# A change to a kernel

A Trainium2 kernel in raw Bass. Each change is traced through the code before it is run; then its result is given, and at the end why.

## The inputs

From the reference program:

~~~python
D_MODEL = 1024
BATCH = 1
SEQ = 256
DEPTH = 1
N_META = 16
BLOCK_Q = 128
EPS = 1e-6
MLA_HEADS = 8
MLA_Q_RANK = 256
MLA_KV_RANK = 256
MLA_NOPE_DIM = 64
MLA_ROPE_DIM = 32
MLA_V_DIM = 64
MLA_QK_DIM = MLA_NOPE_DIM + MLA_ROPE_DIM
ROPE_THETA = 10000.0
DIFF_HEADS = 4
DIFF_HEAD_DIM = 64
DIFF_V_DIM = 2 * DIFF_HEAD_DIM
DIFF_QK_WIDTH = DIFF_HEADS * 2 * DIFF_HEAD_DIM
DIFF_V_WIDTH = DIFF_HEADS * DIFF_V_DIM
NUM_BUCKETS = 32
MAX_DISTANCE = 128
_S1 = MLA_Q_RANK
_S2 = _S1 + MLA_KV_RANK
_S3 = _S2 + MLA_ROPE_DIM
_S4 = _S3 + DIFF_QK_WIDTH
_S5 = _S4 + DIFF_QK_WIDTH
IN_WIDTH = _S5 + DIFF_V_WIDTH
IN_SPLITS = (_S1, _S2, _S3, _S4, _S5)
MIX_WIDTH = MLA_HEADS * MLA_V_DIM + DIFF_V_WIDTH
PEER_HEADS = 8
PEER_N_KEYS = 128
PEER_N_EXPERTS = PEER_N_KEYS * PEER_N_KEYS
PEER_TOPK = 16
PEER_QUERY_DIM = 256
PEER_SUBKEY_DIM = PEER_QUERY_DIM // 2
PEER_CHUNK = 128
N_ATTN_HEADS = 8
HEAD_DIM = 64
ATTN_WIDTH = N_ATTN_HEADS * HEAD_DIM
N_CONV_GROUPS = 8
CONV_GROUP_DIM = 64
def setup_inputs(seed=0):
    out = dict(first_inputs(seed))
    for name, value in second_inputs(seed + 1).items():
        if name != "x":
            out[name + "_2"] = value
    return out
def setup_inputs(seed=0):
    import zlib
    import numpy as np
    out = dict(_drawn_inputs(seed))
    spreads = {}
    factors = {'mla_q_norm': 6.59,
     'mla_kv_norm': 6.169,
     'mla_qk_norm_q': 6.63,
     'mla_qk_norm_k': 6.446,
     'diff_q_norm': 2.882,
     'diff_k_norm': 3.148,
     'diff_subln': 7.587,
     'b_ada_2': 2.935,
     'norm1_g_2': 8.0,
     'norm2_g_2': 8.0,
     'b_merge_2': 22.513,
     'norm3_g_2': 64.0,
     'final_g_2': 7.941,
     'ffn_norm': 3.338,
     'w_attn_out_2': 3.8}
    for name, (base, spread) in spreads.items():
        noise = np.random.default_rng([zlib.crc32(name.encode()), seed]).standard_normal(out[name].shape)
        drawn = base * np.exp(spread * noise) if base else spread * noise
        out[name] = __import__('jax').numpy.asarray(drawn.astype(out[name].dtype))
    for name, factor in factors.items():
        out[name] = (out[name] * factor).astype(out[name].dtype)
    return out
~~~

## The kernel

This version passes the check below. Parts that the changes do not touch are left out, as marked.

~~~python
import math
from contextlib import ExitStack
import numpy as np
import concourse.bass as bass
from concourse import mybir
F32 = mybir.dt.float32
F32R = mybir.dt.float32r
U32 = mybir.dt.uint32
BF16 = mybir.dt.bfloat16
ACT = mybir.ActivationFunctionType
ALU = mybir.AluOpType
AX = mybir.AxisListType.X
P = 128
D = 1024
KD = D // P
SEQ, META = 256, 16
KEYS = META + SEQ
ROWS = (P, P, META)
COL0 = (META, META + P, 0)
QT = 2
EPS = 1e-6
NEG = -1e30
MH, MQR, MKVR, NOPE, ROPE, MV = 8, 256, 256, 64, 32, 64
QK = NOPE + ROPE
HALF = ROPE // 2
DH, DD = 4, 64
# ... lines 27 to 29 left out
C_C, C_ROPE = 0, MQR + MKVR
C_DQ = C_ROPE + ROPE
C_DK = C_DQ + DH * 2 * DD
C_DV = C_DK + DH * 2 * DD
IN_W = C_DV + DH * DV
PH, NK, TOPK, PQ = 8, 128, 16, 256
# ... lines 36 to 38 left out
FF = 2816
FT = FF // P
# ... lines 41 to 44 left out
        self.sem, self.sent = sem, 0
    def mark(self, ins):
        self.sent += 1
        ins.then_inc(self.sem, 1)
# ... lines 49 to 67 left out
def program(nc, t, out):
    ctx = ExitStack()
    with ctx:
        def sb(name, cols, dt=F32, rows=P):
            return ctx.enter_context(nc.sbuf_tensor(name, [rows, cols], dt))
        def sem(name):
            return ctx.enter_context(nc.semaphore(name))
        def signal(name):
            return Signal(sem(name))
        RING, SLOT = 6, 2048
# ... lines 78 to 81 left out
        ring = sb("ring", RING * SLOT)
        ring_at = nc.sbuf_base - 4 * RING * SLOT
        arena = sb("arena", 34848)
# ... lines 85 to 88 left out
        gains = sb("gains", P)[:]
# ... lines 90 to 94 left out
        def area(tensor, at, cols):
            assert at + cols <= tensor.shape[1]
            return tensor[:, at:at + cols]
        W0, W1, W2, WR = 0, 4096, 8192, 12288
        w_slot = [area(arena, o, 4096).rearrange("p (k n) -> p k n", k=KD) for o in (W0, W1, W2)]
# ... lines 100 to 102 left out
        dqT = area(arena, N0, DH * SEQ).rearrange("p (h n) -> p h n", h=DH)
        dkT = area(arena, N0 + DH * SEQ, DH * KEYS).rearrange("p (h n) -> p h n", h=DH)
        R0 = N0 + KD * KEYS
        pr = area(arena, R0, 3 * IN_W).rearrange("p (t n) -> p t n", t=3)
# ... lines 107 to 116 left out
        g_rope = area(arena, G0, 2 * ROPE).rearrange("p (w c) -> p w c", w=2)
        K0 = G0 + 2 * ROPE
        qT = area(arena, K0, MH * SEQ).rearrange("p (h n) -> p h n", h=MH)
# ... lines 120 to 134 stand in the diff
        Y0 = 4 * NM * KEYS
        pT = area(ring, Y0, 4 * 3 * P).rearrange("p (s b n) -> p s b n", s=4, b=3)
        y = area(ring, Y0 + 1536, QT * D).rearrange("p (t d) -> p t d", t=QT)
# ... lines 138 to 141 left out
        keysT = area(arena, R0 + 8192, 2 * PH * NK).rearrange("p (s n) -> p s n", s=2 * PH)
# ... lines 143 to 148 left out
        g_ffn = area(ring, 8960, D)
# ... lines 150 to 188 left out
        c_act = sb("c_act", KD)[:]
        mod = sb("mod", 3 * 2 * KD)[:].rearrange("p (s m k) -> p s m k", s=3, m=2)
        LATE = 27680
        ada_sum = [[area(arena, B0 + 7168, D), area(arena, B0 + 7168 + D, D), gate1]]
# ... lines 193 to 203 stand in the diff
        nrm = area(arena, 2048, QT * D).rearrange("p (t d) -> p t d", t=QT)
        silu = area(arena, 4096, 2 * SEQ).rearrange("p (b n) -> p b n", b=2)
# ... lines 206 to 209 left out
        at = [7680]
# ... lines 211 to 243 left out
        d_full, d_free = signal("d_full"), signal("d_free")
        a_full, a_free = signal("a_full"), signal("a_free")
        fill_dram = nc.dram_tensor("bias_by_distance", [4, KEYS + SEQ], F32, kind="Internal")
        SKEW = P * (KEYS + SEQ + 1)
        skew_dram = nc.dram_tensor("bias_by_distance_skewed", [DH, SKEW], F32, kind="Internal")
        onehot_dram = nc.inline_tensor(bucket_one_hot(), "bucket_one_hot")
        rope_dram = nc.inline_tensor(rope_table(), "rope_table")
        GAIN, n_gain = {}, 0
# ... lines 252 to 262 left out
        ld_c, ld_dk, ld_dq, ld_dv, ld_up, ld_wo = (sem(n) for n in ("ld_c", "ld_dk", "ld_dq", "ld_dv", "ld_up", "ld_wo"))
# ... lines 264 to 271 left out
        dk_ready, dq_ready = signal("dk_ready"), signal("dq_ready")
        head_ready = signal("head_ready")
        lam_sums, lam_exps = signal("lam_sums"), signal("lam_exps")
        stored = sem("stored")
# ... lines 276 to 282 stand in the diff
        mix_hi_ready, mix_lo_ready, conv_in = signal("mix_hi_ready"), signal("mix_lo_ready"), signal("conv_in")
        down_tile = signal("down_tile")
# ... lines 285 to 315 left out
        for i in range(len(STEPS) + 1):
# ... lines 317 to 320 left out
            if i >= 7:
                d_jobs.append(("wo", i - 7, 0))
            if i:
# ... lines 324 to 339 stand in the diff
            a_jobs += [("pq", 0, n), ("ps", 0, n)]
        a_jobs += [("ada", job) for job in ADA_JOBS]
        a_jobs += [("pq", 0, 2), ("pq", 0, 3), ("ps", 0, 2), ("ps", 0, 3)]
        a_jobs += [("hnT", 1, b) for b in range(2)]
        a_jobs += [("pq", 1, n) for n in range(4)] + [("ps", 1, n) for n in range(4)]
        d_at = {job: n for n, job in enumerate(d_jobs)}
        a_at = {job: n for n, job in enumerate(a_jobs)}
        def bank_of(job, at, lane):
            return lane[at[job] % LB]
        def open_bank(pe, job, at, lane, free):
            if at[job] >= LB:
                pe.wait_ge(free.sem, at[job] - LB + 1)
            return bank_of(job, at, lane)
        def full_bank(eng, job, at, lane, full):
            eng.wait_ge(full.sem, at[job] + 1)
# ... lines 355 to 367 stand in the diff
        FIRST = (0, 3 * BLOCKS + len(MIX))
        MIX0 = 3 * BLOCKS
# ... lines 370 to 415 left out
        def _(sp):
            for i, (dst, src) in enumerate(((hx[:, 0], t["x"][0, 0:P]), (hx[:, 1], t["x"][0, P:SEQ]), (hm, t["meta_tokens"]))):
                sp.dma_start(dst, src).then_inc(ld_x[i], 16)
            sp.wait_ge(consts.sem, 1)
            for name, n in gain_src:
                src = t[name].rearrange("a b -> (a b)") if len(t[name].shape) == 2 else t[name].rearrange("a b c -> (a b c)")
                sp.dma_start(gain_rows[GAIN[name]:GAIN[name] + n], src.rearrange("(k p) -> k p", p=P)).then_inc(ld_gain, 16)
            sp.dma_start(gain_rows[conv_row:conv_row + 12], t["conv_w_2"][0].rearrange("a (k p) -> (a k) p", p=P)).then_inc(ld_gain, 16)
            for name in ("diff_q_norm", "diff_k_norm"):
                for c in range(2):
                    sp.dma_start(gain_rows[GAIN[name]:GAIN[name] + 1, c * DD:(c + 1) * DD], t[name]).then_inc(ld_gain, 16)
            for name in ("mla_qk_norm_q", "mla_qk_norm_k"):
                sp.dma_start(gain_rows[GAIN[name]:GAIN[name] + 1, 0:NOPE], t[name][:, 0:NOPE]).then_inc(ld_gain, 16)
            sp.dma_start(onehot, onehot_dram.ap()).then_inc(ld_hot, 16)
            sp.dma_start(rel, t["rel_bias"]).then_inc(ld_hot, 16)
            for i in range(3):
                sp.dma_start(rope[0:ROWS[i], i], rope_dram.ap()[COL0[i]:COL0[i] + ROWS[i]]).then_inc(ld_small, 16)
            for i, name in enumerate(("diff_lambda_q1", "diff_lambda_k1", "diff_lambda_q2", "diff_lambda_k2")):
                sp.dma_start(lam_in[:, i], t[name].to_broadcast([P, DD])).then_inc(ld_small, 16)
            for i, name in enumerate(("mla_qk_norm_q", "mla_qk_norm_k")):
# ... lines 436 to 442 stand in the diff
            sp.dma_start(w_ukv, t["mla_w_ukv"][0].rearrange("(k p) n -> p k n", p=P)).then_inc(ld_up, 16)
            sp.wait_ge(a_full.sem, a_at["c", 2] + 1)
            sp.dma_start(w_slot[0], w_in[:, :, C_DV:C_DV + 512]).then_inc(ld_dv, 16)
# ... lines 446 to 448 left out
            sp.dma_start(bass.AP(skew_dram, 0, [[KEYS + SEQ + 1, P], [SKEW, DH], [1, KEYS + SEQ]]),
                         bass.AP(fill_dram, 0, [[0, P], [KEYS + SEQ, DH], [1, KEYS + SEQ]])).then_inc(st_skew, 16)
            sp.wait_ge(st_skew, 16)
            for tt in range(QT):
                src = bass.AP(skew_dram, SEQ - 1 - P * tt, [[KEYS + SEQ, P], [SKEW, DH], [1, KEYS]])
                sp.dma_start(bias[:, :, tt], src).then_inc(ld_bias, 16)
            w_out = t["w_out"][0].rearrange("(k p) n -> p k n", p=P)
            w_query = t["peer_w_query"][0].rearrange("(k p) n -> p k n", p=P)
            def load_query(n):
# ... lines 458 to 471 stand in the diff
            load_query(3)
            def ffn_loads(f):
                w_gu = t[f"ffn{f + 1}_w_gu_2"][0].rearrange("(k p) n -> p k n", p=P)
                w_down = t[f"ffn{f + 1}_w_down_2"][0].rearrange("(j p) n -> p j n", p=P)
                def block_loads(b, parity, waits):
                    for c in range(3):
# ... lines 478 to 480 left out
                        src = w_gu[:, :, bass.ds(b * 256 + c * FF, 256)] if c < 2 else w_down[:, bass.ds(b * 2, 2), :]
                        sp.dma_start(dst, src).then_inc(w_ld[slot], 16)
# ... lines 483 to 522 left out
            sp.dma_start(g_final, t["final_g_2"].unsqueeze(0).to_broadcast([P, D])).then_inc(ld_final, 16)
# ... lines 524 to 528 left out
        def _(pool):
            gp = nc.gpsimd
# ... lines 531 to 539 left out
            consts.step(pool, gp.memset(seen, 1.0))
            consts.step(pool, gp.affine_select(out=seen, in_=seen, compare_op=ALU.is_gt, fill=0.0, base=0,
                                               pattern=[[1, P]], channel_multiplier=-1))
# ... lines 543 to 564 stand in the diff
                                                       fill=NEG, base=META + P * tt, pattern=[[0, DH], [-1, KEYS]],
                                                       channel_multiplier=1))
            def final_scale(s):
                if s == 0:
                    pool.wait_ge(a_free.sem, a_at["ada", "columns"] + 1)
# ... lines 570 to 575 left out
            pool.wait_ge(d_full.sem, d_at["wo", 1, 1] + 1)
# ... lines 577 to 600 left out
        def _(sc_e):
            ac = nc.scalar
            def root(name, rows=P):
                k, cols, width = norm_at[name]
                sc_e.wait_ge(sums.sem, k + 1)
                roots.mark(ac.activation(rstd[0:rows, cols], stats[0:rows, cols], ACT.Sqrt, bias=eps[0:rows], scale=1.0 / width))
            def evac(job, pairs, scale=1.0):
                bank = full_bank(sc_e, job, a_at, lane_a, a_full)
                for dst, src in pairs(bank):
                    last = ac.activation(dst, src, ACT.Copy, scale=scale)
                a_free.mark(last)
            ac.dma_start(w_slot[0], t["w_in"][0].rearrange("(k p) n -> p k n", p=P)[:, :, C_C:C_C + 512]).then_inc(ld_c, 16)
# ... lines 613 to 619 left out
            for tt in range(3):
                evac(("rope", tt), lambda b: [(pr[0:ROWS[tt], tt, C_ROPE:C_ROPE + ROPE], b[0:ROWS[tt], 0:ROPE])])
            for tt in range(3):
# ... lines 623 to 633 stand in the diff
                        evac(("q", tt, n), lambda b: [(q_row[:, tt, n * 512:n * 512 + w], b[:, 0:w])])
                for n in range(2):
                    def kv(b):
                        b = b[0:ROWS[tt], :].rearrange("p (h c) -> p h c", h=4)
                        k4 = k_row[0:ROWS[tt], tt].rearrange("p (h c) -> p h c", h=MH)[:, 4 * n:4 * n + 4, 0:NOPE]
# ... lines 639 to 658 stand in the diff
                        evac(("qT", tt, n), lambda b: [(qT[0:QK, 4 * n:4 * n + 4, P * tt:P * tt + P],
                                                        b[0:QK, :].rearrange("p (h n) -> p h n", h=4))],
                             scale=gains[0:QK, GAIN["mla_qk_norm_q"]:GAIN["mla_qk_norm_q"] + 1])
                for n in range(2):
# ... lines 663 to 668 stand in the diff
                if i < len(STEPS):
# ... lines 670 to 672 left out
                    if i >= 2:
                        sc_e.wait_ge(a_full.sem, a_at["pT", i - 2, maps(STEPS[i - 2][1])[-1]] + 1)
                    for m in range(4):
                        last = ac.activation(pb[i % 2][:, m, 0:nk], sc[i % 2][:, m, 0:nk], ACT.Exp,
# ... lines 677 to 688 stand in the diff
                    for m in maps(g):
# ... lines 690 to 695 stand in the diff
                tt, h0, nh = PIECES[piece]
# ... lines 697 to 754 left out
            def u_high(s, tt):
                sc_e.wait_ge(mod_ready.sem, s + 1)
                turn, cols = QT * s + tt, slice(tt * P, (tt + 1) * P)
                def high(j, ready):
                    sc_e.wait_ge(ready.sem, 2 * turn + j % 2 + 1)
                    chunk = slice(2 * j, 2 * j + 2)
# ... lines 761 to 771 left out
            for group in range(QT * GROUPS):
# ... lines 773 to 785 left out
                if group == 5:
                    for n in range(4):
                        evac_query("ps", 1, n)
                    sc_e.wait_ge(a_free.sem, len(a_jobs))
# ... lines 790 to 875 left out
        def _(pe):
# ... lines 877 to 879 left out
            def a_bank(job):
                return open_bank(pe, job, a_at, lane_a, a_free)
            def flip(bank, at, src, rows, cols):
                return te.transpose(bank[0:cols, at:at + rows], src, ident[0:rows, 0:rows])
# ... lines 884 to 895 left out
            def chunk(name, rhs, width, tiles):
                for tt in tiles:
                    bank = a_bank((name, tt))
                    pe.wait_ge(d_free.sem, d_at["nT", tt, 1] + 1)
                    for k in range(KD):
                        last = te.matmul(bank[0:ROWS[tt], 0:width], nT[:, k, COL0[tt]:COL0[tt] + ROWS[tt]], rhs[:, k],
                                         start=(k == 0), stop=(k == KD - 1))
                    a_full.mark(last)
# ... lines 904 to 914 left out
            for tt in range(3):
                pe.wait_ge(c_row_ready.sem, tt + 1)
                bank = d_bank(("cT", tt))
# ... lines 918 to 927 stand in the diff
                    if tt < QT:
                        w = 512 if n == 0 else MH * QK - 512
                        bank = a_bank(("q", tt, n))
# ... lines 931 to 933 left out
                for n in range(2):
                    bank = a_bank(("kv", tt, n))
                    for k in range(2):
# ... lines 937 to 967 stand in the diff
                    for j in range(4):
                        last = flip(bank, j * P, y[:, tt, (4 * b + j) * P:(4 * b + j + 1) * P], P, P)
# ... lines 970 to 975 left out
            def turn_keys(n):
                pe.wait_ge(ld_keys, 16)
                bank = a_bank(("keysT", n))
                for j in range(4):
                    last = flip(bank, j * P, keys[:, 4 * n + j], P, P)
                a_full.mark(last)
# ... lines 982 to 993 left out
            def key_scores(tt, n):
                pe.wait_ge(a_free.sem, a_at["pq", tt, n] + 1)
# ... lines 996 to 998 left out
                a_full.mark(last)
            for i in range(len(STEPS) + 1):
# ... lines 1001 to 1008 stand in the diff
                            h = 4 * g + m
                            ins = te.matmul(bank[:, 0:nk], qT[0:QK, h, P * tt:P * tt + P], kT[0:QK, h, 0:nk], start=True, stop=True)
                        else:
# ... lines 1012 to 1017 stand in the diff
                if i == 7:
                    pe.wait_ge(ld_wo, 32)
# ... lines 1020 to 1027 stand in the diff
                        pe.wait_ge(p_ready.sem, i)
                    else:
                        pe.wait_ge(a_ready.sem, 2 * tt + g - 1)
                    for m in maps(g):
                        bank = a_bank(("pT", i - 1, m))
                        src = pb[(i - 1) % 2][:, m]
# ... lines 1034 to 1038 left out
                    for m in maps(g):
                        pe.wait_ge(a_free.sem, a_at["pT", i - 1, m] + 1)
# ... lines 1041 to 1048 left out
                        s = m
                        te.matmul(dst, pT[0:META, s, 0], v[0:META, 2, vc], start=True, stop=False)
# ... lines 1051 to 1056 stand in the diff
                        m, k = divmod(col, KD)
                        last = te.matmul(bank[:, col:col + 1], ada_sum[s][m][:, k * P:(k + 1) * P], ones[:, 0:1], start=True, stop=True)
# ... lines 1059 to 1063 left out
            pe.wait_ge(d_free.sem, d_at["hnT", 0, 1] + 1)
# ... lines 1065 to 1070 left out
            pe.wait_ge(d_free.sem, d_at["yT", 1, 1] + 1)
            for n in range(2):
                write_out(n, 1)
            pe.wait_ge(ada_used.sem, ada_count(0, False))
# ... lines 1075 to 1107 left out
            for group in range(QT * GROUPS):
                if group == GROUPS:
                    pe.wait_ge(a_free.sem, len(a_jobs))
# ... lines 1111 to 1113 left out
                if group == 0:
                    pe.wait_ge(a_free.sem, a_at["hnT", 1, 1] + 1)
# ... lines 1116 to 1121 left out
            def modulation(s, *jobs):
                pe.wait_ge(ada_used.sem, ada_count(s, jobs == ("columns",)))
# ... lines 1124 to 1285 left out
        def _(ve):
# ... lines 1287 to 1303 left out
            for tt in range(3):
                r = ROWS[tt]
                src = hx[:, tt] if tt < QT else hm
# ... lines 1307 to 1309 left out
            for tt in range(3):
                r = ROWS[tt]
                src = hx[:, tt] if tt < QT else hm
# ... lines 1313 to 1315 left out
            def sum_ada(count):
                for _ in range(count):
                    n = ada_next[0]
                    s, m, k = ADA[n]
                    if n == 0:
                        ve.wait_ge(c_ready.sem, 1)
                    if (s, m) not in ada_at:
# ... lines 1323 to 1330 stand in the diff
            gains_ready.step(ve, v.tensor_copy(gains, bank[:, 0:P]))
            d_free.mark(v.tensor_copy(small[:, 0:1], bank[:, 0:1]))
            for tt in range(3):
                r = ROWS[tt]
                for b in range(2):
                    bank = take(("nT", tt, b))
                    g = GAIN["attn_norm"] + 4 * b
# ... lines 1338 to 1344 stand in the diff
                last = v.tensor_copy(fill[:, n * 512:n * 512 + w], bank[0:4, 0:w])
                d_free.step(ve, last)
# ... lines 1347 to 1352 left out
            for tt in range(3):
                r = ROWS[tt]
                ve.wait_ge(a_free.sem, a_at["c", tt] + 1)
                src = pr[0:r, tt, 0:512].rearrange("p (g w) -> p g w", g=2)
# ... lines 1357 to 1361 left out
            for tt in range(3):
                r = ROWS[tt]
# ... lines 1364 to 1370 stand in the diff
                g = GAIN["mla_q_norm"]
                d_free.mark(v.tensor_tensor(cT[:, :, COL0[tt]:COL0[tt] + r], bank[:, 0:4 * r].rearrange("p (k n) -> p k n", k=4),
                                            spread(gains[:, g:g + 4], P, 4, r), ALU.mult))
            def half_heads(name, tt, c, ready):
                r = ROWS[tt]
                src = pr[0:r, tt, c:c + 512].rearrange("p (g w) -> p g w", w=DD)
                if ready is None:
                    sum_squares((name, tt), src, r)
                else:
                    ready.mark(v.tensor_tensor(src, src, spread(invert((name, tt), r), r, 8, DD), ALU.mult))
            for tt in range(3):
                ve.wait_ge(a_free.sem, a_at["dk", tt] + 1)
                half_heads("dk", tt, C_DK, None)
# ... lines 1384 to 1400 stand in the diff
                if which == "k":
# ... lines 1402 to 1412 stand in the diff
                for j in range(2):
                    tab = cs[:, j].unsqueeze(1).unsqueeze(1).to_broadcast([r, MH, 2, HALF])
# ... lines 1415 to 1420 stand in the diff
                ve.wait_ge(d_free.sem, d_free.sent)
                yd = y[:, tt, 512:].rearrange("p (h c) -> p h c", h=DH)
# ... lines 1423 to 1426 left out
            def y_turned(tt):
                for b in range(2):
                    bank = take(("yT", tt, b))
                    dst = yT[tt][:, 4 * b:4 * b + 4]
                    src = bank[:, :].rearrange("p (k n) -> p k n", k=4)
# ... lines 1432 to 1440 left out
            def normed(tt):
# ... lines 1442 to 1446 left out
                ve.wait_ge(ld_gffn, 16)
                hn_ready.mark(v.scalar_tensor_tensor(out=hn[tt], in0=hx[:, tt], scalar=inv, in1=g_ffn, op0=ALU.mult, op1=ALU.mult))
            ve.wait_ge(bias_ready.sem, 5)
            for i in range(len(STEPS) + 1):
# ... lines 1451 to 1463 left out
                if i:
# ... lines 1465 to 1486 left out
                    if g < 2:
                        d_free.mark(v.tensor_tensor(dst.rearrange("p (h c) -> p h c", h=4), bank[:, 0:256].rearrange("p (h c) -> p h c", h=4),
# ... lines 1489 to 1494 stand in the diff
                bank = take(("hnT", 0, b))
                d_free.mark(v.tensor_copy(hnT[:, 4 * b:4 * b + 4, 0:P], bank[:, :].rearrange("p (k n) -> p k n", k=4)))
# ... lines 1497 to 1500 left out
            at = 0
# ... lines 1502 to 1526 left out
            def u_parts(s, tt):
# ... lines 1528 to 1535 left out
                for j in range(4):
                    ve.wait_ge((u_front if j < 2 else u_back).sem, 2 * turn + j % 2 + 1)
                    ve.wait_ge(u_hi_ready.sem, 4 * turn + j + 1)
                    chunk = slice(2 * j, 2 * j + 2)
# ... lines 1540 to 1558 left out
            def top_keys(tt, part):
                segs = range(4 * part, 4 * part + 4)
                ve.wait_ge(a_free.sem, a_at["ps", tt, part] + 1)
# ... lines 1562 to 1656 left out
            ve.wait_ge(a_full.sem, a_at["ada", ADA_JOBS[-1]] + 1)
# ... lines 1658 to 1698 left out
            def ffn_rows(f):
                def tile(j, c):
# ... lines 1701 to 1705 left out
                    ve.wait_ge(h_order.sem, order + 1)
                    v.tensor_copy(h_hi[:, c], hT[:, c]).then_inc(h_order.sem, 1)
                    ve.wait_ge(h_order.sem, order + 2)
# ... lines 1709 to 1844 left out
~~~

## The check

Each version is built for the chip and then run in the instruction-level simulator with its race detector on. The run must end, and the outputs must be finite and agree with the reference within bounds. A version can fail by a data race, a semaphore race, a deadlock, NaN or inf, wrong values, a read of memory that it has not written, or a refusal by the build. The simulator fills memory that was never written with NaN and refuses most reads of bytes that still belong to an earlier tile.

## Change 1, to the kernel above

~~~diff
--- before.py
+++ after.py
@@ -120,15 +120,15 @@
         kT = area(arena, K0 + MH * SEQ, MH * KEYS).rearrange("p (h n) -> p h n", h=MH)
         q_row = area(arena, W1, 2 * MH * QK).rearrange("p (t n) -> p t n", t=2)
         k_row = area(arena, W1 + 2 * MH * QK, 3 * MH * QK).rearrange("p (t n) -> p t n", t=3)
-        v_row = area(arena, W2, 3 * MH * MV).rearrange("p (t n) -> p t n", t=3)
-        rot = area(arena, W2 + 3 * MH * MV, 3 * MH * ROPE).rearrange("p (s h c) -> p s h c", s=3, h=MH)
+        v_row = area(ring, 8960, 3 * MH * MV).rearrange("p (t n) -> p t n", t=3)
+        rot = [area(ring, at, MH * ROPE).rearrange("p (h c) -> p h c", h=MH) for at in (10496, 10752, 12032)]
         dv_row = area(arena, W2 + 2304, 3 * DH * DV).rearrange("p (t n) -> p t n", t=3)
         wo_half = [area(arena, R0 + 4096 * i, 4096).rearrange("p (k n) -> p k n", k=KD) for i in range(2)]
         y_sq_at = ((arena, W2 + 3840), (ring, 2176))
         xn = area(ring, 0, 3 * D).rearrange("p (t d) -> p t d", t=3)
         fill = area(ring, 3072, KEYS + SEQ)[0:4]
         onehot = area(ring, 3616, KEYS + SEQ)[0:BUCKETS]
-        tmp = area(ring, 4352, 1024)
+        tmp = area(ring, 11008, 1024)
         NM = 4
         sc = [area(ring, i * NM * KEYS, NM * KEYS).rearrange("p (m n) -> p m n", m=NM) for i in range(2)]
         pb = [area(ring, (2 + i) * NM * KEYS, NM * KEYS).rearrange("p (m n) -> p m n", m=NM) for i in range(2)]
@@ -193,11 +193,12 @@
         ada_sum.append([area(arena, LATE + 4096 + m * D, D) for m in range(3)])
         ada_sum.append([gates[2], ada_sum[1][1], ada_sum[1][2]])
         ADA = [(s, m, k) for s in range(2) for k in range(KD) for m in range(3)] + [(2, m, k) for m in range(3) for k in range(KD)]
-        ADA_BUFS = 4
-        ada_head = [area(ring, at, D) for at in (0, D, 2 * D, 9984)]
-        ada_late = [area(arena, LATE + D * i, D) for i in range(ADA_BUFS)]
+        ADA_HEAD, ADA_LATE = 3, 4
+        ada_bufs = [area(ring, D * i, D) for i in range(ADA_HEAD)] + [area(arena, LATE + D * i, D) for i in range(ADA_LATE)]
         def ada_buf(n):
-            return (ada_late if ADA[n][0] else ada_head)[n % ADA_BUFS]
+            return n % ADA_HEAD if n < 24 else ADA_HEAD + (n - 24) % ADA_LATE
+        def ada_turn(n):
+            return n // ADA_HEAD if n < 24 else (n - 24) // ADA_LATE
         def ada_count(s, columns):
             return 24 * s + (24 if s < 2 else 16 if columns else 24)
         uT = area(arena, 0, KD * SEQ).rearrange("p (k n) -> p k n", k=KD)
@@ -276,7 +277,7 @@
         ld_wq = [sem(f"ld_wq{i}") for i in range(4)]
         ld_keys, ld_gffn = sem("ld_keys"), sem("ld_gffn")
         hn_ready, c_ready = signal("hn_ready"), signal("c_ready")
-        ld_ada, ld_ada_bias = [sem(f"ld_ada{i}") for i in range(ADA_BUFS)], sem("ld_ada_bias")
+        ld_ada, ld_ada_bias = [sem(f"ld_ada{i}") for i in range(ADA_HEAD + ADA_LATE)], sem("ld_ada_bias")
         gps, ada_used = signal("gps"), signal("ada_used")
         ada_full, ada_free, mod_ready = (signal(n) for n in ("ada_full", "ada_free", "mod_ready"))
         hi_ready, lo_ready = signal("hi_ready"), signal("lo_ready")
@@ -324,16 +325,21 @@
                 d_jobs.append(("o", i - 1))
         d_jobs += [("hnT", 0, b) for b in range(2)] + [("yT", 1, b) for b in range(2)] + [("wo", n, 1) for n in range(2)]
         a_jobs = [("c", tt) for tt in range(3)] + [("rope", tt) for tt in range(3)] + [("dk", tt) for tt in range(3)]
-        a_jobs += [("dq", tt) for tt in range(QT)]
-        for tt in range(3):
+        for tt in (0, 2):
             a_jobs += [("q", tt, n) for n in range(2) if tt < QT] + [("kv", tt, n) for n in range(2)]
-        a_jobs += [("dv", tt) for tt in range(3)] + [("dkT", tt) for tt in range(3)] + [("dqT", tt) for tt in range(QT)]
-        for tt in range(3):
+        a_jobs += [("dq", tt) for tt in range(QT)] + [("dv", 0)]
+        for tt in (0, 2):
             a_jobs += [("qT", tt, n) for n in range(2) if tt < QT] + [("kT", tt, n) for n in range(2)]
+        a_jobs.append(("dv", 1))
         for i, (tt, g) in enumerate(STEPS):
-            if i < 4:
-                a_jobs.append(("keysT", i))
+            if 2 <= i < 6:
+                a_jobs.append(("keysT", i - 2))
             a_jobs += [("pT", i, m) for m in maps(g)]
+            if i == 0:
+                a_jobs += [("dv", 2)] + [("dkT", tt) for tt in range(3)] + [("dqT", tt) for tt in range(QT)]
+                a_jobs += [("q", 1, n) for n in range(2)] + [("kv", 1, n) for n in range(2)]
+            if i == 2:
+                a_jobs += [("qT", 1, n) for n in range(2)] + [("kT", 1, n) for n in range(2)]
         ADA_JOBS = ("columns", 0, 1)
         ADA_BANK = {"columns": 2, 0: 3, 1: 2}
         for n in range(2):
@@ -355,13 +361,14 @@
             return bank_of(job, at, lane)
         norms, col = [], 0
         for names, n, width in ([[("x", tt) for tt in range(3)], 1, D], [[("c", tt) for tt in range(3)], 2, 256],
-                                [[("dk", tt) for tt in range(3)] + [("dq", tt) for tt in range(QT)], 8, DD],
-                                [[("q", 0), ("k", 0), ("q", 1), ("k", 1), ("k", 2)], MH, QK],
+                                [[("dk", tt) for tt in range(3)], 8, DD], [[("q", 0), ("k", 0), ("k", 2)], MH, QK],
+                                [[("dq", tt) for tt in range(QT)], 8, DD], [[("q", 1), ("k", 1)], MH, QK],
                                 [[("subln", 0)], DH, DV], [[("h1", 0)], 1, D], [[("subln", 1)], DH, DV], [[("h1", 1)], 1, D]):
             for name in names:
                 norms.append((name, col, n, width))
                 col += n
         norm_at = {name: (k, slice(c, c + n), width) for k, (name, c, n, width) in enumerate(norms)}
+        HEADS = [("q", 0), ("k", 0), ("k", 2), ("q", 1), ("k", 1)]
         ROWS_OF = {("x", 2): META, ("c", 2): META, ("dk", 2): META, ("k", 2): META}
         BLOCKS = FT // 2
         MIX = [("in", n) for n in range(20)] + [("conv", n) for n in range(2)] + [("attn", n) for n in range(2)] + [("out", n) for n in range(4)]
@@ -436,7 +443,6 @@
                 sp.dma_start(g_rope[:, i], t[name][:, NOPE:QK].to_broadcast([P, ROPE])).then_inc(ld_small, 16)
             w_in = t["w_in"][0].rearrange("(k p) n -> p k n", p=P)
             sp.dma_start(w_rope, w_in[:, :, C_ROPE:C_ROPE + ROPE]).then_inc(ld_rope_w, 16)
-            sp.dma_start(g_ffn, t["ffn_norm"].to_broadcast([P, D])).then_inc(ld_gffn, 16)
             sp.dma_start(w_slot[1], w_in[:, :, C_DK:C_DK + 512]).then_inc(ld_dk, 16)
             sp.dma_start(w_slot[2], w_in[:, :, C_DQ:C_DQ + 512]).then_inc(ld_dq, 16)
             sp.dma_start(w_uq, t["mla_w_uq"][0].rearrange("(k p) n -> p k n", p=P)).then_inc(ld_up, 16)
@@ -458,14 +464,16 @@
                 sp.dma_start(wq_chunk[n], w_query[:, :, n * 512:(n + 1) * 512]).then_inc(ld_wq[n], 16)
             sp.wait_ge(a_full.sem, a_at["dv", 2] + 1)
             sp.dma_start(keys, t["peer_sub_keys"][0].rearrange("h s n d -> n (h s) d")).then_inc(ld_keys, 16)
-            sp.wait_ge(a_full.sem, a_at["dqT", QT - 1] + 1)
-            sp.wait_ge(head_ready.sem, 1)
+            sp.wait_ge(a_full.sem, a_at["kv", 1, 1] + 1)
+            sp.wait_ge(head_ready.sem, 4)
             for n in range(2):
                 sp.dma_start(wo_half[n], w_out[:, :, n * 512:(n + 1) * 512]).then_inc(ld_wo, 16)
-            sp.wait_ge(a_full.sem, a_at["kT", 2, 1] + 1)
+            sp.wait_ge(a_full.sem, a_at["kT", 1, 1] + 1)
             load_query(1)
             sp.wait_ge(a_full.sem, a_at["keysT", 3] + 1)
             load_query(0)
+            sp.wait_ge(d_full.sem, d_at["o", 5] + 1)
+            sp.dma_start(g_ffn, t["ffn_norm"].to_broadcast([P, D])).then_inc(ld_gffn, 16)
             sp.wait_ge(d_full.sem, d_at["o", len(STEPS) - 1] + 1)
             load_query(2)
             sp.wait_ge(d_full.sem, d_at["wo", 1, 1] + 1)
@@ -543,22 +551,22 @@
             def load_ada(*loads):
                 for n in loads:
                     s, m, k = ADA[n]
-                    if n >= ADA_BUFS:
-                        pool.wait_ge(ada_used.sem, n - ADA_BUFS + 1)
+                    if ada_turn(n):
+                        pool.wait_ge(ada_used.sem, n - (ADA_LATE if s else ADA_HEAD) + 1)
                     src = t["w_ada_2"][0, k * P:(k + 1) * P, (3 * s + m) * D:(3 * s + m + 1) * D]
-                    gp.dma_start(ada_buf(n), src).then_inc(ld_ada[n % ADA_BUFS], 16)
+                    gp.dma_start(ada_bufs[ada_buf(n)], src).then_inc(ld_ada[ada_buf(n)], 16)
             def begin_sums(*sums_of):
                 for s, m in sums_of:
                     gps.step(pool, gp.memset(ada_sum[s][m], 0.0))
                     gp.dma_start(ada_sum[s][m][0:1], t["b_ada_2"][:, (3 * s + m) * D:(3 * s + m + 1) * D]).then_inc(ld_ada_bias, 16)
             begin_sums(*((0, m) for m in range(3)))
             pool.wait_ge(d_full.sem, d_at["nT", 2, 1] + 1)
-            load_ada(*range(ADA_BUFS))
+            load_ada(*range(ADA_HEAD))
             bias_ready.step(pool, gp.memset(mask, 0.0))
             for tt in range(QT):
                 bias_ready.step(pool, gp.affine_select(out=mask[:, tt], in_=mask[:, tt], compare_op=ALU.is_ge, fill=NEG,
                                                        base=META + P * tt, pattern=[[-1, KEYS]], channel_multiplier=1))
-            load_ada(*range(ADA_BUFS, 10))
+            load_ada(*range(ADA_HEAD, 10))
             pool.wait_ge(ld_bias, 32)
             for tt in range(QT):
                 bias_ready.step(pool, gp.affine_select(out=bias[:, :, tt], in_=bias[:, :, tt], compare_op=ALU.is_ge,
@@ -623,11 +631,9 @@
                 root(("c", tt), ROWS[tt])
             for tt in range(3):
                 evac(("dk", tt), lambda b: [(pr[0:ROWS[tt], tt, C_DK:C_DK + 512], b[0:ROWS[tt], :])])
-            for tt in range(QT):
-                evac(("dq", tt), lambda b: [(pr[:, tt, C_DQ:C_DQ + 512], b[:, :])])
             for tt in range(3):
                 root(("dk", tt), ROWS[tt])
-            for tt in range(3):
+            def evac_up(tt):
                 for n in range(2):
                     if tt < QT:
                         w = 512 if n == 0 else MH * QK - 512
@@ -639,20 +645,11 @@
                         v4 = v_row[0:ROWS[tt], tt].rearrange("p (h c) -> p h c", h=MH)[:, 4 * n:4 * n + 4]
                         return [(k4, b[:, :, 0:NOPE]), (v4, b[:, :, NOPE:])]
                     evac(("kv", tt, n), kv)
-            for tt in range(QT):
-                root(("dq", tt))
-            for tt in range(3):
+            def evac_dv(tt):
                 evac(("dv", tt), lambda b: [(dv_row[0:ROWS[tt], tt], b[0:ROWS[tt], :])])
-            for tt in range(3):
-                r = ROWS[tt]
-                evac(("dkT", tt), lambda b: [(dkT[:, :, COL0[tt]:COL0[tt] + r], b[:, 0:4 * r].rearrange("p (h n) -> p h n", h=4))],
-                     scale=gains[:, GAIN["diff_k_norm"]:GAIN["diff_k_norm"] + 1])
-            for tt in range(QT):
-                evac(("dqT", tt), lambda b: [(dqT[:, :, P * tt:P * tt + P], b[:, :].rearrange("p (h n) -> p h n", h=4))],
-                     scale=gains[:, GAIN["diff_q_norm"]:GAIN["diff_q_norm"] + 1])
-            for name in (("q", 0), ("k", 0), ("q", 1), ("k", 1), ("k", 2)):
-                root(name, ROWS_OF.get(name, P))
-            for tt in range(3):
+            def evac_dq(tt):
+                evac(("dq", tt), lambda b: [(pr[:, tt, C_DQ:C_DQ + 512], b[:, :])])
+            def evac_turned(tt):
                 r = ROWS[tt]
                 for n in range(2):
                     if tt < QT:
@@ -663,6 +660,25 @@
                     evac(("kT", tt, n), lambda b: [(kT[0:QK, 4 * n:4 * n + 4, COL0[tt]:COL0[tt] + r],
                                                     b[0:QK, 0:4 * r].rearrange("p (h n) -> p h n", h=4))],
                          scale=gains[0:QK, GAIN["mla_qk_norm_k"]:GAIN["mla_qk_norm_k"] + 1])
+            def evac_diff():
+                for tt in range(3):
+                    r = ROWS[tt]
+                    evac(("dkT", tt), lambda b: [(dkT[:, :, COL0[tt]:COL0[tt] + r], b[:, 0:4 * r].rearrange("p (h n) -> p h n", h=4))],
+                         scale=gains[:, GAIN["diff_k_norm"]:GAIN["diff_k_norm"] + 1])
+                for tt in range(QT):
+                    evac(("dqT", tt), lambda b: [(dqT[:, :, P * tt:P * tt + P], b[:, :].rearrange("p (h n) -> p h n", h=4))],
+                         scale=gains[:, GAIN["diff_q_norm"]:GAIN["diff_q_norm"] + 1])
+            evac_up(0)
+            evac_up(2)
+            evac_dq(0)
+            for name in (("q", 0), ("k", 0), ("k", 2)):
+                root(name, ROWS_OF.get(name, P))
+            evac_dq(1)
+            evac_dv(0)
+            evac_turned(0)
+            evac_turned(2)
+            for tt in range(QT):
+                root(("dq", tt))
             sc_e.wait_ge(lam_sums.sem, 1)
             lam_exps.mark(ac.activation(lam[:, 2:4], lam[:, 0:2], ACT.Exp))
             for i in range(len(STEPS) + 1):
@@ -677,12 +693,14 @@
                                              bias=small[:, 16 * i + 4 + m:16 * i + 5 + m],
                                              accum_out=small[:, 16 * i + 8 + m:16 * i + 9 + m])
                     p_ready.mark(last)
+                if i == 0:
+                    evac_dv(1)
                 if i == len(STEPS):
                     root(("h1", 0))
                 if i:
                     tt, g = STEPS[i - 1]
-                    if i < 5:
-                        n = i - 1
+                    if 3 <= i < 7:
+                        n = i - 3
                         evac(("keysT", n), lambda b: [(keysT[:, 4 * n:4 * n + 4], b[:, :].rearrange("p (s n) -> p s n", s=4))])
                     if i >= 2:
                         sc_e.wait_ge(d_full.sem, d_at["o", i - 2] + 1)
@@ -690,6 +708,14 @@
                         s = m
                         evac(("pT", i - 1, m), lambda b: [(pT[0:META, s, 0], b[0:META, 0:P]),
                                                           (pT[:, s, 1:2 + tt], b[:, P:P * (2 + tt)].rearrange("p (k n) -> p k n", n=P))])
+                if i == 1:
+                    evac_dv(2)
+                    evac_diff()
+                    evac_up(1)
+                    for name in (("q", 1), ("k", 1)):
+                        root(name)
+                if i == 3:
+                    evac_turned(1)
                 if i == 4:
                     root(("subln", 0))
             def soft(piece):
@@ -918,10 +944,7 @@
                 for j in range(4):
                     last = flip(bank, j * ROWS[tt], pr[0:ROWS[tt], tt, j * P:(j + 1) * P], ROWS[tt], P)
                 d_full.mark(last)
-            pe.wait_ge(ld_dq, 16)
-            chunk("dq", w_slot[2], 512, range(QT))
-            pe.wait_ge(ld_up, 32)
-            for tt in range(3):
+            def up_heads(tt):
                 pe.wait_ge(d_free.sem, d_at["cT", tt] + 1)
                 cols = slice(COL0[tt], COL0[tt] + ROWS[tt])
                 for n in range(2):
@@ -937,31 +960,39 @@
                         last = te.matmul(bank[0:ROWS[tt], :], cT[:, 2 + k, cols], w_ukv[:, k, n * 512:(n + 1) * 512],
                                          start=(k == 0), stop=(k == 1))
                     a_full.mark(last)
-            pe.wait_ge(ld_dv, 16)
-            chunk("dv", w_slot[0], 512, range(3))
-            for tt in range(3):
-                pe.wait_ge(dk_ready.sem, tt + 1)
-                bank = a_bank(("dkT", tt))
-                for h in range(DH):
-                    last = flip(bank, h * ROWS[tt], pr[0:ROWS[tt], tt, C_DK + h * P:C_DK + (h + 1) * P], ROWS[tt], P)
-                a_full.mark(last)
-            for tt in range(QT):
-                pe.wait_ge(dq_ready.sem, tt + 1)
-                bank = a_bank(("dqT", tt))
-                for h in range(DH):
-                    last = flip(bank, h * P, pr[:, tt, C_DQ + h * P:C_DQ + (h + 1) * P], P, P)
-                a_full.mark(last)
-            for tt in range(3):
+            def turn_diff():
+                for tt in range(3):
+                    pe.wait_ge(dk_ready.sem, tt + 1)
+                    bank = a_bank(("dkT", tt))
+                    for h in range(DH):
+                        last = flip(bank, h * ROWS[tt], pr[0:ROWS[tt], tt, C_DK + h * P:C_DK + (h + 1) * P], ROWS[tt], P)
+                    a_full.mark(last)
+                for tt in range(QT):
+                    pe.wait_ge(dq_ready.sem, tt + 1)
+                    bank = a_bank(("dqT", tt))
+                    for h in range(DH):
+                        last = flip(bank, h * P, pr[:, tt, C_DQ + h * P:C_DQ + (h + 1) * P], P, P)
+                    a_full.mark(last)
+            def turn_heads(tt):
                 for which, row in (("q", q_row), ("k", k_row)):
                     if which == "q" and tt == 2:
                         continue
-                    pe.wait_ge(head_ready.sem, {("q", 0): 1, ("k", 0): 2, ("q", 1): 3, ("k", 1): 4, ("k", 2): 5}[which, tt])
+                    pe.wait_ge(head_ready.sem, HEADS.index((which, tt)) + 1)
                     for n in range(2):
                         bank = a_bank((which + "T", tt, n))
                         for j in range(4):
                             h = 4 * n + j
                             last = flip(bank, j * ROWS[tt], row[0:ROWS[tt], tt, h * QK:(h + 1) * QK], ROWS[tt], QK)
                         a_full.mark(last)
+            pe.wait_ge(ld_up, 32)
+            up_heads(0)
+            up_heads(2)
+            pe.wait_ge(ld_dq, 16)
+            chunk("dq", w_slot[2], 512, range(QT))
+            pe.wait_ge(ld_dv, 16)
+            chunk("dv", w_slot[0], 512, (0,))
+            turn_heads(0)
+            turn_heads(2)
             def turn_y(tt):
                 for b in range(2):
                     bank = d_bank(("yT", tt, b))
@@ -1001,8 +1032,8 @@
                 if i < len(STEPS):
                     tt, g = STEPS[i]
                     nk = META + P * (tt + 1)
-                    if i == 0:
-                        pe.wait_ge(a_free.sem, a_at["kT", 2, 1] + 1)
+                    if i in (0, 2, 4):
+                        pe.wait_ge(a_free.sem, a_at[{0: ("kT", 2, 1), 2: ("dqT", 1), 4: ("kT", 1, 1)}[i]] + 1)
                     for m in range(4):
                         bank = d_bank(("s", i, m))
                         if g < 2:
@@ -1012,6 +1043,8 @@
                             h, c = 2 * (g - 2) + m // 2, DD * (m % 2)
                             ins = te.matmul(bank[:, 0:nk], dqT[c:c + DD, h, P * tt:P * tt + P], dkT[c:c + DD, h, 0:nk], start=True, stop=True)
                         d_full.mark(ins)
+                if i == 0:
+                    chunk("dv", w_slot[0], 512, (1,))
                 if i == 6:
                     pe.wait_ge(y_ready.sem, 1)
                     turn_y(0)
@@ -1020,8 +1053,8 @@
                     pe.wait_ge(d_free.sem, d_at["yT", 0, 1] + 1)
                 if i >= 7:
                     write_out(i - 7, 0)
-                if 1 <= i < 5:
-                    turn_keys(i - 1)
+                if 3 <= i < 7:
+                    turn_keys(i - 3)
                 if i:
                     tt, g = STEPS[i - 1]
                     if g < 2:
@@ -1051,6 +1084,12 @@
                         for k in range(tt + 1):
                             last = te.matmul(dst, pT[:, s, 1 + k], v[:, k, vc], start=False, stop=(k == tt))
                     d_full.mark(last)
+                if i == 1:
+                    chunk("dv", w_slot[0], 512, (2,))
+                    turn_diff()
+                    up_heads(1)
+                if i == 3:
+                    turn_heads(1)
             def over_partitions(bank, s, job):
                 if job == "columns":
                     for col in range(2 * KD):
@@ -1323,8 +1362,8 @@
                         ve.wait_ge(ld_ada_bias, 16 * (3 if s == 0 else 7 if s == 1 or m == 0 else 9))
                     else:
                         ve.wait_ge(ada_used.sem, ada_at[s, m] + 1)
-                    ve.wait_ge(ld_ada[n % ADA_BUFS], 16 * (n // ADA_BUFS + 1))
-                    ada_used.mark(v.scalar_tensor_tensor(out=ada_sum[s][m], in0=ada_buf(n), scalar=c_act[:, k:k + 1], in1=ada_sum[s][m],
+                    ve.wait_ge(ld_ada[ada_buf(n)], 16 * (ada_turn(n) + 1))
+                    ada_used.mark(v.scalar_tensor_tensor(out=ada_sum[s][m], in0=ada_bufs[ada_buf(n)], scalar=c_act[:, k:k + 1], in1=ada_sum[s][m],
                                                          op0=ALU.mult, op1=ALU.add))
                     ada_next[0], ada_at[s, m] = n + 1, n
             bank = take("gains")
@@ -1338,7 +1377,7 @@
                     d_free.mark(v.tensor_tensor(nT[:, 4 * b:4 * b + 4, COL0[tt]:COL0[tt] + r],
                                                 bank[:, 0:4 * r].rearrange("p (k n) -> p k n", k=4),
                                                 spread(gains[:, g:g + 4], P, 4, r), ALU.mult))
-            sum_ada(4)
+            sum_ada(5)
             for n in range(2):
                 w = (512, KEYS + SEQ - 512)[n]
                 bank = take(("fill", n))
@@ -1364,7 +1403,7 @@
                 inv = invert(("c", tt), r)
                 src = pr[0:r, tt, 0:512].rearrange("p (g w) -> p g w", g=2)
                 c_row_ready.mark(v.tensor_tensor(src, src, spread(inv, r, 2, 256), ALU.mult))
-            sum_ada(10)
+            sum_ada(13)
             for tt in range(3):
                 r = ROWS[tt]
                 bank = take(("cT", tt))
@@ -1384,17 +1423,10 @@
             sum_ada(6)
             for tt in range(3):
                 half_heads("dk", tt, C_DK, dk_ready)
-            for tt in range(QT):
-                ve.wait_ge(a_free.sem, a_at["dq", tt] + 1)
-                half_heads("dq", tt, C_DQ, None)
-            sum_ada(4)
-            for tt in range(QT):
-                half_heads("dq", tt, C_DQ, dq_ready)
-            order = [("q", 0), ("k", 0), ("q", 1), ("k", 1), ("k", 2)]
             def heads(which, tt):
                 row = (q_row if which == "q" else k_row)[0:ROWS[tt], tt]
                 return row.rearrange("p (h c) -> p h c", h=MH)
-            for which, tt in order:
+            def head_sums(which, tt):
                 r = ROWS[tt]
                 ve.wait_ge(a_free.sem, a_at["q" if which == "q" else "kv", tt, 1] + 1)
                 hd = heads(which, tt)
@@ -1402,11 +1434,11 @@
                     krope = pr[0:r, tt, C_ROPE:C_ROPE + ROPE].unsqueeze(1).to_broadcast([r, MH, ROPE])
                     step(v.tensor_copy(hd[:, :, NOPE:], krope))
                 sum_squares((which, tt), hd, r)
-            for which, tt in order:
+            def turned_heads(which, tt):
                 r = ROWS[tt]
                 hd = heads(which, tt)
                 step(v.tensor_tensor(hd, hd, spread(invert((which, tt), r), r, MH, QK), ALU.mult))
-                a4, b4, g4 = (rot[0:r, s] for s in range(3))
+                a4, b4, g4 = (x[0:r] for x in rot)
                 step(v.tensor_tensor(g4, hd[:, :, NOPE:], g_rope[0:r, 0 if which == "q" else 1].unsqueeze(1).to_broadcast([r, MH, ROPE]), ALU.mult))
                 cs = rope[0:r, tt].rearrange("p (w c) -> p w c", w=2)
                 halves = [x.rearrange("p h (w c) -> p h w c", w=2) for x in (a4, b4, g4)]
@@ -1415,6 +1447,15 @@
                     step(v.tensor_tensor(halves[j], halves[2], tab, ALU.mult))
                 step(v.tensor_tensor(hd[:, :, NOPE:NOPE + HALF], halves[0][:, :, 0], halves[1][:, :, 1], ALU.subtract))
                 head_ready.mark(v.tensor_tensor(hd[:, :, NOPE + HALF:], halves[0][:, :, 1], halves[1][:, :, 0], ALU.add))
+            for which, tt in HEADS[:3]:
+                head_sums(which, tt)
+            for which, tt in HEADS[:3]:
+                turned_heads(which, tt)
+            for tt in range(QT):
+                ve.wait_ge(a_free.sem, a_at["dq", tt] + 1)
+                half_heads("dq", tt, C_DQ, None)
+            for tt in range(QT):
+                half_heads("dq", tt, C_DQ, dq_ready)
             ve.wait_ge(lam_exps.sem, 1)
             step(v.tensor_scalar(lam[:, 0:1], lam[:, 2:3], LAMBDA_INIT, lam[:, 3:4], ALU.add, ALU.subtract))
             def y_normed(tt):
@@ -1489,6 +1530,12 @@
                                                     spread(rz, P, 4, MV), ALU.mult))
                     else:
                         d_free.mark(v.tensor_copy(dst, bank[:, 0:256]))
+                    if i == 1:
+                        for which, t in HEADS[3:]:
+                            head_sums(which, t)
+                    if i == 2:
+                        for which, t in HEADS[3:]:
+                            turned_heads(which, t)
                     if i == 4:
                         y_normed(0)
             for b in range(2):
~~~

### Trace

1. The hunks in order, without judgement.
- Layout: `v_row` moves to ring 8960..10496, `rot` becomes three pieces at ring 10496, 10752 and 12032, `tmp` moves to ring 11008..12032.
- ADA buffers: three head buffers at ring 0..3072 and four late ones at arena `LATE`, seven `ld_ada` semaphores, `ada_turn`.
- `a_jobs`, `norms`, `HEADS`: tile 1 of q/k/v and the diff heads move into the step loop, and `keysT` comes two steps later.
- SP: `g_ffn`, `wo_half` and `load_query(1)` get later waits.
- Pool: buffer waits and ranges.
- ACT, PE and VE: the same work split into helpers and reordered; `sum_ada` counts 5, 13, 6; waits at i = 0, 2, 4.

2. Ring space. The ring has 6 × 2048 = 12288 columns. `sc` and `pb` take 0..4352, `pT` 4352..5888, `y` 5888..7936. `v_row` takes 1536 columns, to 10496; two `rot` pieces end at 11008; `tmp` ends at 12032; the last `rot` ends at 12288. None of these overlap. The old fourth ADA head buffer (9984..11008) is gone, so `v_row` does not meet it. Other early tenants of 11008..12288 would be declared in lines left out.

3. `g_ffn` covers 8960..9984, inside `v_row`. Could its DMA overwrite live v? The load now follows `d_at["o", 5] + 1`. The printed waits (`2 * tt + g - 1`, `subln` 0 at i = 4) fit steps (0,0)..(0,3),(1,0)..(1,3), so step 5 is (1,1), the last that reads `v_row`. PE matmuls complete in order, so this closes. `normed` still waits `ld_gffn`, and SP reaches the load at PE's i = 6, without a cycle.

4. ADA counts. Head loads n = 0, 1, 2 go to buffers 0, 1, 2 with turn 0. n = 3 has turn 1 and waits `ada_used` >= 1; n = 23 has buffer 2, turn 7, waits >= 21, and VE expects 16 × 8. n = 24 uses buffer 3, turn 0; n = 28 waits >= 25. One load per semaphore is in flight, and no load meets unread data. The sums are 5 + 13 + 6 = 24, as 4 + 10 + 6 + 4 was, so ring 0..3072 is read out before `sc` is first written. n = 24 no longer waits for `ada_used`; the waits around that load are left out, but the old bound of 21 was met before attention began and guarded nothing there.

5. Can the head loads deadlock? Pool issues 0..2, builds the mask, then 3..9. VE sums 0..4 before `fill`, which needs loads 3 and 4; these wait only for 1 and 2 sums. Load 8 waits for 6 sums, so it waits for `sum_ada(13)`, reached through `fill` and the c norms without Pool. Loads from 10 on follow `ld_bias`, which depends on `fill` and c, both earlier. No cycle.

6. Order of the a lane. Jobs: c, rope, dk, q0, kv0, kv2, dq0, dq1, dv0, qT0, kT0, kT2, dv1, pT0, dv2, dkT, dqT, q1, kv1, pT1, keysT0, pT2, qT1, kT1, keysT1, pT3.
- PE: `up_heads(0)`, `up_heads(2)`, dq, dv0, heads 0 and 2; at i = 0 dv1; at i = 1 pT0, dv2, `turn_diff`, `up_heads(1)`; at i = 2 pT1; at i = 3 keysT0, pT2, `turn_heads(1)`. It agrees.
- ACT: the same sequence with roots between. `keysT` n = 3 is at i = 6 in both, against `i - 2` = 3 at i = 5 in the list, before pT5. It agrees.

7. Norm order. VE sums dk×3, q0, k0, k2, dq0, dq1, then q1, k1 at i = 1, then subln 0. `norms` has that order, and ACT's roots are issued in it. Each count of `sums` and `roots` means the intended entry.

8. Waits between engines. ACT's root of q0 comes before `evac_dq(1)`; VE's first three `head_sums` need only kv0 and kv2 evacuated, so they proceed. VE's dq sums follow `turned_heads`, which need roots already issued. At i = 1 VE waits for `kv,1,1` after o 0; PE makes it after PV 0, ACT evacuates it after exp 1, and exp 1 needs only VE's earlier half of i = 1. At i = 2 VE turns q1, k1; PE waits for head_ready 4 and 5 at the end of i = 3, after scores 3. i = 4 waits for `kT,1,1`, evacuated at ACT's i = 3. No cycle.

9. Does data exist when read? Steps 0..3 have nk = 144, so `kT` columns 0..144 are meta and tile 0, covered by the `kT,2,1` wait. Diff scores start at i = 2 behind `dqT,1`. PV 2, at i = 3, waits for later a_free counts that cover dv0 and dv2. PV 4 likewise covers kv1 and dv1. Tile 1's transposes write other columns than the scores read.

10. Overlays. `dqT` and `dkT` begin at N0; `R0 = N0 + KD * KEYS` suggests `nT` is there. dv2 is its last reader and PE issues it before `turn_diff`, whose marks gate ACT's writes. `dv_row` covers the dq weights, whose matmuls precede dv0. `q_row`/`k_row` at W1 are last read by `kT,1,1`, which `load_query(1)` awaits. That chunk's own address is left out.

11. `wo_half` covers `pr`. The last VE read of `pr` is krope in `head_sums("k", 1)`. Both tile 1 sums precede `turned_heads("q", 1)`, whose mark is the fourth, and SP waits `head_ready` 4. The flips of dk and dq precede `kv,1,1`, also awaited. `cT` and the up weights are finished at that mark too. `keysT` (R0 + 8192) is written only after PE's i = 3, past `up_heads(1)`. Keys load after dv2 now means before the tile 1 up projections; its address is left out, and a `w_slot[0]` home would suit the unchanged `load_query(0)` wait.

12. `tmp` and `rot` in the loop. At i = 1 the sums write `tmp`; the old address 4352 would overlap `pT`'s columns, 11008 does not. `rot` no longer shares W2 with dq weights. In VE, `for which, t in HEADS[3:]` makes `t` local there; no printed VE line uses the tensor table.

13. Weighing. No printed fault is found. The riskiest access is the `g_ffn` DMA over `v_row`, closed by `sp.wait_ge(d_full.sem, d_at["o", 5] + 1)`; next is `wo_half` over `pr`, closed by `head_ready` 4. Residual doubt is about hidden ring tenants and the address of `keys`. The forecast is a pass.

Verdict before the run: it passes the check (chance of passing: 84 in 100).

### Result

The version passed the check.

## Why change 1 passed

A near version failed with a data race:

~~~text
RaceCondition: Single-core race (core 0)
WRITE(arena) without proper synchronization with prior op READ(arena) which is PE instruction #136, but this WRITE is only synchronized with PE instructions through #131.
Prior Instruction I-4022 :  PE Matmult out=[dt.float32@quad_a_set:[[2048, 128], [1, 512]]] in=[dt.float32@arena_set+10240:[[34848, 128], [1, 512]], dt.float32@arena_set+13776:[[34848, 128], [1, 128]]] start_tensor_calc=False stop_tensor_calc=False tile_size=(128, 128) tile_position=(0, 0) 
[cut]
~~~

From that version to this one:

~~~diff
--- before.py
+++ after.py
@@ -122,5 +122,5 @@
         k_row = area(arena, W1 + 2 * MH * QK, 3 * MH * QK).rearrange("p (t n) -> p t n", t=3)
         v_row = area(ring, 8960, 3 * MH * MV).rearrange("p (t n) -> p t n", t=3)
-        rot = area(arena, W2 + 3 * MH * MV, 3 * MH * ROPE).rearrange("p (s h c) -> p s h c", s=3, h=MH)
+        rot = [area(ring, at, MH * ROPE).rearrange("p (h c) -> p h c", h=MH) for at in (10496, 10752, 12032)]
         dv_row = area(arena, W2 + 2304, 3 * DH * DV).rearrange("p (t n) -> p t n", t=3)
         wo_half = [area(arena, R0 + 4096 * i, 4096).rearrange("p (k n) -> p k n", k=KD) for i in range(2)]
@@ -1439,5 +1439,5 @@
                 hd = heads(which, tt)
                 step(v.tensor_tensor(hd, hd, spread(invert((which, tt), r), r, MH, QK), ALU.mult))
-                a4, b4, g4 = (rot[0:r, s] for s in range(3))
+                a4, b4, g4 = (x[0:r] for x in rot)
                 step(v.tensor_tensor(g4, hd[:, :, NOPE:], g_rope[0:r, 0 if which == "q" else 1].unsqueeze(1).to_broadcast([r, MH, ROPE]), ALU.mult))
                 cs = rope[0:r, tt].rearrange("p (w c) -> p w c", w=2)
~~~

The tightest place is the RoPE scratch. Change 1 lets the Vector engine turn q and k heads before both dq tiles are projected, while `w_slot[2]` (arena 8192 to 12288) still holds the dq weights. The line that keeps this right is `rot = [area(ring, at, MH * ROPE)...for at in (10496, 10752, 12032)]`.

The near version kept `rot` at W2 + 1536, arena 9728 to 10496. Its third part, `g4`, starts at 10240 and is written first. The message's PE read starts at 10240 with 512 columns: weight chunk k = 4 of `w_slot[2]`, in `chunk("dq", ...)`. The other operand, 13776, fits tile 1 if `nT` starts at 12544, a base that is not printed. The printed part of the message does not name the writer, but the two versions differ only in `rot`, and of its three parts only `g4` (10240 to 10496) meets the columns of that read, so it is the `g4` product.

The counts agree. If #136 is k = 4 of tile 1, #131 ends tile 0. ACT issues `evac_dq(0)`, then the q and k roots, then `evac_dq(1)`, so a root carries only dq tile 0 to the Vector engine. The earlier kernel issued both dq tiles before the q and kv jobs, whose evacuations `ve.wait_ge` awaited. The rule, a write must be ordered after the prior read, comes from the message.

On a chip. No chip run of this version is shown, and a pass in the simulator leaves that open.

The trace in hindsight. The forecast was right. Step 12 decided the central point, that `rot` "no longer shares W2 with dq weights", but in one clause. Step 8 had the other half, the q0 root before `evac_dq(1)`, and used it only against deadlock; step 13 then ranked `g_ffn` over `v_row` as riskiest and left `rot` out. 

The pass settles, for the simulator, the doubts about hidden ring tenants, the address of `keys` and the first late ADA loads. Steps 2, 4, 10, 11 and 12 rested partly on left-out lines: other ring tenants, the waits around load 24, the base of `nT`, the homes of `keys` and the query chunk, and the use of `tmp` in `sum_squares`. Step 3 inferred `STEPS`.

To carry over. When a change moves work ahead of a matmul group, check each scratch that the moved work writes against the weight slot that group still reads, and find which tile's completion the writer's waits really carry.
